# A change to a kernel

A Trainium2 kernel in raw Bass. Each change is traced through the code before it is run; then its result is given, and at the end why.

## The inputs

From the reference program:

~~~python
D_MODEL = 1024
BATCH = 1
SEQ = 256
DEPTH = 1
CHUNK = 64
N_PREV_CHUNKS = 8
BAND = N_PREV_CHUNKS + 1
D_MIX = D_MODEL
HEAD_DIM = 64
ATTN_WIDTH = D_MIX // 2
N_ATTN_HEADS = ATTN_WIDTH // HEAD_DIM
CONV_WIDTH = D_MIX // 4
CONV_K = 3
POOL_WIDTH = D_MIX - ATTN_WIDTH - CONV_WIDTH
POOL_WINDOWS = (2, 4, 8, 16)
N_POOL_GROUPS = len(POOL_WINDOWS)
POOL_GROUP = POOL_WIDTH // N_POOL_GROUPS
REL_CLIP = 128
D_IN = 3 * ATTN_WIDTH + 3 * CONV_WIDTH + POOL_WIDTH
D_FF = 4 * D_MODEL
EPS = 1e-6
NEG_INF = -1e30
DEPTH_2 = 2
MEM_DIM = D_MODEL // 4
MEM_HEADS = MEM_DIM // HEAD_DIM
MEM_LEN = 256
FOX_DIM = D_MODEL - MEM_DIM
FOX_HEADS = FOX_DIM // HEAD_DIM
CONV_DIM = D_MODEL - MEM_DIM
CONV_WIDTH_2 = 31
Q_BLOCK = 128
D_FF_2 = ((8 * D_MODEL // 3 + 127) // 128) * 128
N_EXPERTS = 8
TOP_K = 2
EXPERT_FF = 7 * D_MODEL // 2
EXPERT_BLOCK = 128
N_FOX = (DEPTH_2 + 1) // 2
N_CONV = DEPTH_2 // 2
NEG_INF_2 = -1e30
_drawn_inputs = setup_inputs
def setup_inputs(seed=0):
    out = dict(first_inputs(seed))
    for name, value in second_inputs(seed + 1).items():
        if name != "x":
            out[name + "_2"] = value
    return out
def setup_inputs(seed=0):
    import zlib
    import numpy as np
    out = dict(_drawn_inputs(seed))
    spreads = {}
    factors = {'q_norm_g': 6.065,
     'k_norm_g': 6.351,
     'rel_bias': 5.111,
     'norm_mix_2': 8.0,
     'norm_mem_2': 8.0,
     'norm_ffn_2': 5.003,
     'g_mq_2': 8.0,
     'g_mk_2': 8.0,
     'fox_g_q_2': 8.0,
     'fox_g_k_2': 8.0,
     'conv_b_in_2': 8.0,
     'conv_dw_b_2': 31.204,
     'conv_ln_g_2': 41.022,
     'conv_ln_b_2': 64.0}
    for name, (base, spread) in spreads.items():
        noise = np.random.default_rng([zlib.crc32(name.encode()), seed]).standard_normal(out[name].shape)
        drawn = base * np.exp(spread * noise) if base else spread * noise
        out[name] = __import__('jax').numpy.asarray(drawn.astype(out[name].dtype))
    for name, factor in factors.items():
        out[name] = (out[name] * factor).astype(out[name].dtype)
    return out
~~~

## The kernel

This version passes the check below. Parts that the changes do not touch are left out, as marked.

~~~python
from contextlib import ExitStack
import concourse.bass as bass
from concourse import mybir
F32 = mybir.dt.float32
F32R = mybir.dt.float32r
I32 = mybir.dt.int32
U32 = mybir.dt.uint32
ALU = mybir.AluOpType
ACT = mybir.ActivationFunctionType
AX_X = mybir.AxisListType.X
P = 128
D = 1024
KT = D // P
S = 256
NB = S // P
HD = 64
EPS = 1e-6
GRAN = 2048
NRAW = 6
NSPLIT = 3
# ... lines 21 to 24 left out
POOL_WINDOWS = (2, 4, 8, 16)
DW_K = 31
CONV_TILES = 6
PE_TAPS = 16
N_DIAG = 12
N_EXPERTS = 8
EXPERT_FF = 3584
# ... lines 32 to 37 stand in the diff
A_TILES = 12
MEM_CHUNKS = range(2, 6)
GQ0, GK0, GFQ, GFK, GMQ0, GMK0, GMQ1, GMK1 = range(8)
REL_LEN = 2 * 255 + 1
def bcast(ap, n):
    return bass.AP(ap.tensor, ap.offset, [*[list(d) for d in ap.ap], [0, n]])
def a_at(buf, name, kt, n=1):
# ... lines 45 to 85 left out
def block_kernel(nc, a, out):
# ... lines 87 to 95 left out
        for half in range(2):
# ... lines 97 to 102 left out
    eg, eu, ed = a["moe_w_gate_2"][0], a["moe_w_up_2"][0], a["moe_w_down_2"][0]
# ... lines 104 to 138 left out
    NG = len(stream)
    assert NG == at["moe"]["g"] and MOE_GRANULES % NRAW == 0 and MOE_GRANULES % NSPLIT == 0
    raw_count, seen = [], [0] * NRAW
# ... lines 142 to 147 left out
    with ctx:
        def sb(name, shape, dt=F32, stack=ctx):
            return stack.enter_context(nc.sbuf_tensor(name, shape, dt))
        def sem(name):
            return ctx.enter_context(nc.semaphore(name))
        x = sb("x", [P, NB, D])
        raw = sb("raw", [P, NRAW, GRAN])
        w_hi = sb("w_hi", [P, NSPLIT, GRAN], F32R)
        w_lo = sb("w_lo", [P, NSPLIT, GRAN], F32R)
# ... lines 157 to 164 left out
        rstd = sb("rstd", [P, 8, NB])
# ... lines 166 to 168 left out
        iota = sb("iota", [P, P])
# ... lines 170 to 239 left out
        y_sb = sb("y_sb", [P, D], stack=moes)
        zrow = sb("zrow", [P, NB, D], stack=moes)
        z_hi = sb("z_hi", [P, NB, D], F32R, stack=moes)
        z_lo = sb("z_lo", [P, NB, D], F32R, stack=moes)
        pick = sb("pick", [P, NB, P], F32R, stack=moes)
        pickg = sb("pickg", [P, NB, P], stack=moes)
        pickgT = sb("pickgT", [P, S], stack=moes)
        gain_b = sb("gain_b", [P, D], stack=moes)
        router = sb("router", [P, KT, N_EXPERTS], stack=moes)
        router_hi = sb("router_hi", [P, KT, N_EXPERTS], F32R, stack=moes)
        router_lo = sb("router_lo", [P, KT, N_EXPERTS], F32R, stack=moes)
        logit_t = sb("logit_t", [N_EXPERTS, S], stack=moes)
        logit = sb("logit", [P, NB, N_EXPERTS], stack=moes)
        top = sb("top", [P, NB, N_EXPERTS], stack=moes)
        topi = sb("topi", [P, NB, N_EXPERTS], U32, stack=moes)
        topf = sb("topf", [P, NB, N_EXPERTS], stack=moes)
        gate = sb("gate", [P, 4, NB], stack=moes)
        onehot = sb("onehot", [P, 2, NB, N_EXPERTS], stack=moes)
        chosen = sb("chosen", [P, NB, N_EXPERTS], stack=moes)
        rank = sb("rank", [P, NB, 2 * N_EXPERTS + 1], stack=moes)
        gates = sb("gates", [P, NB, 2 * N_EXPERTS], stack=moes)
        count = sb("count", [P, 2], stack=moes)
        n_items = sb("n_items", [P, 1], I32, stack=moes)
        moes.close()
        bank = [ctx.enter_context(nc.psum_tensor(f"bank{i}", [P, 512], F32)) for i in range(8)]
        rel_rows_dram = nc.dram_tensor("rel_rows_dram", (REL_HEADS, REL_LEN + 1), F32, kind="Internal").ap()
        rel_band_dram = nc.dram_tensor("rel_band_dram", (REL_HEADS, P, 384), F32, kind="Internal").ap()
        x_in = [sem(f"x_in{h}") for h in range(2)]
        raw_in = [sem(f"raw_in{i}") for i in range(NRAW)]
        hi_made, lo_made, w_used = sem("hi_made"), sem("lo_made"), sem("w_used")
        start_in, mem_in, const_in, early_in, l1_in, l2_in, moe_in = (
            sem(n) for n in ("start_in", "mem_in", "const_in", "early_in", "l1_in", "l2_in", "moe_in"))
        rel_in, rel_ext, rel_out, rel_band, rel_back = (
            sem(n) for n in ("rel_in", "rel_ext", "rel_out", "rel_band", "rel_back"))
        pool_zero, mask_made = sem("pool_zero"), sem("mask_made")
        ss_made, rstd_made = sem("ss_made"), sem("rstd_made")
        kv_act, kv_dve = sem("kv_act"), sem("kv_dve")
        t_psum, t_act, t_dve = sem("t_psum"), sem("t_act"), sem("t_dve")
        j_act, j_dve, x_upd = sem("j_act"), sem("j_dve"), sem("x_upd")
        sq_made, qss_made, qroot_made, qk_made = (sem(n) for n in ("sq_made", "qss_made", "qroot_made", "qk_made"))
        s_psum, s_sb, s_max, s_exp = sem("s_psum"), sem("s_sb"), sem("s_max"), sem("s_exp")
        p_psum, p_sb, o_psum, o_sb = sem("p_psum"), sem("p_sb"), sem("o_psum"), sem("o_sb")
        y_made, m_made, pool_psum, cp_hi, cp_lo = (sem(n) for n in ("y_made", "m_made", "pool_psum", "cp_hi", "cp_lo"))
        f_made, silu_made, h_made = sem("f_made"), sem("silu_made"), sem("h_made")
        lf_x, lf_ln, lf_made, lf_hi_made, lf_lo_made, c_psum, c_sb, dec_psum, dec_sb = (
            sem(n) for n in ("lf_x", "lf_ln", "lf_made", "lf_hi_made", "lf_lo_made", "c_psum", "c_sb", "dec_psum", "dec_sb"))
        diag_made, tap_used, dw_acc = sem("diag_made"), sem("tap_used"), sem("dw_acc")
        mu_psum, cent_made, sqc_made, var_psum, sd_made, ln_made, silu2 = (
            sem(n) for n in ("mu_psum", "cent_made", "sqc_made", "var_psum", "sd_made", "ln_made", "silu2"))
        ln_hi, ln_lo = sem("ln_hi"), sem("ln_lo")
        z_made, zhi_made, zlo_made, gap_made, router_hi_made, router_lo_made, r_sb, rt_psum, r_psum, g_exp, ch_made, rk_psum, items_made = (
            sem(n) for n in ("z_made", "zhi_made", "zlo_made", "gap_made", "router_hi_made", "router_lo_made", "r_sb", "rt_psum", "r_psum", "g_exp", "ch_made", "rk_psum", "items_made"))
        pickg_made, pick_made, y_act, y_dve, sc_psum = sem("pickg_made"), sem("pick_made"), sem("y_act"), sem("y_dve"), sem("sc_psum")
        act_own, dve_own, pool_own = sem("act_own"), sem("dve_own"), sem("pool_own")
        out_done = sem("out_done")
        def raw_at(g, n):
            return raw[:, g % NRAW, 0:n]
        def n_el(g):
            return stream[g][1] * stream[g][2]
        def act_steps(t):
            return sum(k in "ab" for k in tkinds[:t + 1])
        def dve_steps(t):
# ... lines 302 to 307 left out
        LOADS = dict(
            const=[(hcol[0:HD, :], a["g_heads"]),
                   (hcol[HD:P, :], a["g_heads"]), (negtri[:], a["c_negtri"]), (iota[:], a["c_iota"]),
                   (pr[:], a["c_masks"])],
            early=[(invcnt[:], a["c_invcnt"]), (cw[:], a["conv_w"]), (pscale[:], a["pool_scale"])],
            l1=[(fb[:], bass.AP(a["fox_b_f_2"].tensor, 0, [[0, P], [1, FOX_HEADS]]))],
            l2=[(cb_in[:], a["conv_b_in_2"]), (dw[:], a["conv_dw_2"]), (dwb[:], a["conv_dw_b_2"]),
                (lng[:], a["conv_ln_g_2"]), (lnb[:], a["conv_ln_b_2"])],
            moe=[(router[:], a["moe_router_2"][0].rearrange("(t p) e -> p t e", p=P)),
                 (gain_b[:], bass.AP(a["norm_ffn_2"].tensor, D, [[0, P], [1, D]]))],
# ... lines 318 to 328 left out
        at_x = dict(norm2=4, ff0=4, nmix0=8, nffn0=12, ff1=12, nmix1=16, nffn1=20, moe=20)
# ... lines 330 to 334 left out
        def _(sp):
            sp.dma_start(ident[:], a["c_ident"]).then_inc(start_in, 16)
            sp.dma_start(gcol[:], a["g_norms"]).then_inc(start_in, 16)
            for h in range(2):
                sp.dma_start(x[:, :, h * 512:(h + 1) * 512], tokens(a["x"][0])[:, :, h * 512:(h + 1) * 512])\
                    .then_inc(x_in[h], 16)
            for g, (parts, kts, n) in enumerate(stream):
                if g >= NRAW:
                    sp.wait_ge(lo_made, g - NRAW + 1)
                if len(parts) == 1:
                    sp.dma_start(raw_at(g, kts * n).rearrange("p (t n) -> p t n", t=kts), parts[0])\
                        .then_inc(raw_in[g % NRAW], 16)
                else:
# ... lines 348 to 371 stand in the diff
            sp.wait_ge(items_made, 1)
            items = sp.value_load(n_items[0:1, 0:1], min_val=N_EXPERTS, max_val=2 * N_EXPERTS)
# ... lines 374 to 379 stand in the diff
            sp.wait_ge(out_done, 16 * NB)
        @block.gpsimd
        def _(pool):
            pool.memset(pool_w[:], 0.0).then_inc(pool_zero, 1)
            own = [1]
            pool.memset(mhalf[:], -0.5).then_inc(pool_own, 1)
            def roots(mean, sums, count, width, done):
                own[0] += 1
                pool.tensor_scalar(mean, sums, 1.0 / count, EPS, ALU.mult, ALU.add).then_inc(pool_own, 1)
                pool.wait_ge(pool_own, own[0])
                pool.tensor_tensor(done, mean, mhalf[:, 0:width], ALU.pow)\
                    .then_inc(rstd_made if count == D else qroot_made, 1)
            def norm(n):
                pool.wait_ge(ss_made, 2 * (n + 1))
                roots(ms[:, n, :], ss[:, n, :], D, NB, rstd[:, n, :])
# ... lines 395 to 403 left out
                norm(n)
            heads_norm(2, FOX_HEADS)
            heads_norm(3, FOX_HEADS)
            heads_norm(4, MEM_HEADS)
            heads_norm(5, MEM_HEADS)
            for n in (NFFN0, NMEM1, NMIX1):
                norm(n)
# ... lines 411 to 416 stand in the diff
                if base is None:
                    if t >= 2:
                        if tkinds[t - 2] in "bd":
                            pe.wait_ge(t_dve, dve_steps(t - 2))
                        else:
                            pe.wait_ge(t_act, act_steps(t - 2))
                    b = bank[6 + t % 2]
                for k, src in enumerate(sources):
# ... lines 425 to 433 left out
            def across(g, n, lhs, kt0, outs, first, last, middle=None):
                slot = g % NSPLIT
                for kk in range(4):
                    if kk == 2 and middle is not None:
                        middle()
                    wh = w_hi[:, slot, kk * n:(kk + 1) * n]
                    wl = w_lo[:, slot, kk * n:(kk + 1) * n]
                    for b, o in enumerate(outs):
                        mm = parts3([o], lhs(0, kt0 + kk, b), lhs(1, kt0 + kk, b), [wh], [wl],
                                    first and kk == 0, last and kk == 3)
                mm.then_inc(w_used, 1)
            def down(g, lhs, kt0, outs, first, last):
                slot = g % NSPLIT
                for kk in range(2):
                    wh = [w_hi[:, slot, kk * D + h * 512:kk * D + (h + 1) * 512] for h in range(2)]
                    wl = [w_lo[:, slot, kk * D + h * 512:kk * D + (h + 1) * 512] for h in range(2)]
                    for b, o in enumerate(outs):
                        mm = parts3(o, lhs(0, kt0 + kk, b), lhs(1, kt0 + kk, b), wh, wl,
                                    first and kk == 0, last and kk == 1)
                mm.then_inc(w_used, 1)
            def a_tile(name):
                return lambda part, kt, b: a_at((a_hi, a_lo)[part], name, kt)[:, 0, b * P:(b + 1) * P]
            def norm_t(name, half, src, made, count):
                pe.wait_ge(made, count)
# ... lines 458 to 464 left out
            def job(j, g, n, name, norm, middle):
                outs = [bank[2 * (j % 2) + b][:, 0:n] for b in range(NB)]
                for half in range(2):
                    if norm:
                        norm_ready(name, half)
                    pe.wait_ge(lo_made, g + half + 1)
# ... lines 471 to 479 left out
            def out_jobs(stage, mixed, name):
                j, g = at[stage]["j"], at[stage]["g"]
                for k in range(2):
# ... lines 483 to 485 left out
                    for half in range(2):
                        if k == 1 and half == 1:
                            x_t(name, 0)
                        pe.wait_ge(lo_made, g + 2 * k + half + 1)
                        across(g + 2 * k + half, 512, a_tile(mixed), 4 * half, outs, half == 0, half == 1)
            def mem_half(g, half, middle=None):
                pe.wait_ge(lo_made, g + 1)
# ... lines 493 to 581 left out
            for c in range(FF0_CHUNKS + 1):
                ups = [bank[4 + b][:] for b in range(NB)]
                if c < FF0_CHUNKS:
                    if c >= 1:
                        pe.wait_ge(f_made, 2 * c)
                    pe.wait_ge(lo_made, g + 1)
# ... lines 588 to 599 left out
                if c < FF0_CHUNKS:
                    pe.wait_ge(lo_made, g + 1)
# ... lines 602 to 605 left out
                if c >= 1:
# ... lines 607 to 609 left out
                    for k in range(2):
                        pe.wait_ge(lo_made, g + 1)
# ... lines 612 to 657 left out
            for c in range(FF1_CHUNKS + 1):
                ups = [bank[4 + b][:] for b in range(NB)]
                if c < FF1_CHUNKS:
                    if c >= 1:
                        pe.wait_ge(h_made, 2 * c)
                    pe.wait_ge(lo_made, g + 1)
# ... lines 664 to 673 left out
                if c < FF1_CHUNKS:
                    pe.wait_ge(lo_made, g + 1)
# ... lines 676 to 679 left out
                if c >= 1:
# ... lines 681 to 683 left out
                    pe.wait_ge(lo_made, g + 1)
# ... lines 685 to 773 left out
            items = pe.value_load(n_items[0:1, 0:1], min_val=N_EXPERTS, max_val=2 * N_EXPERTS)
# ... lines 775 to 833 left out
        def _(act):
# ... lines 835 to 837 left out
            def chained(ins):
                own[0] += 1
                ins.then_inc(act_own, 1)
                act.wait_ge(act_own, own[0])
            def hi(g):
                act.wait_ge(raw_in[g % NRAW], raw_count[g])
                if g >= NSPLIT:
                    act.wait_ge(w_used, g - NSPLIT + 1)
                n = n_el(g)
                act.activation(w_hi[:, g % NSPLIT, 0:n], raw_at(g, n), ACT.Copy).then_inc(hi_made, 1)
# ... lines 848 to 853 left out
            def t_hi(t, dst, scales=(1.0, 1.0)):
                act.wait_ge(t_psum, t + 1)
                src = bank[6 + t % 2]
                if scales[0] == 1.0:
                    act.activation(dst, src[:].rearrange("p (k s) -> p k s", k=2), ACT.Copy).then_inc(t_act, 1)
                else:
                    act.activation(dst[:, 0, :], src[:, 0:S], ACT.Copy, scale=scales[0])
                    act.activation(dst[:, 1, :], src[:, S:2 * S], ACT.Copy, scale=scales[1]).then_inc(t_act, 1)
# ... lines 862 to 876 left out
            def out_norm(stage, name, n):
# ... lines 878 to 881 left out
                act.wait_ge(w_used, g + 3)
# ... lines 883 to 885 left out
            def mem_out(stage, name, n, m, dst):
# ... lines 887 to 891 left out
                act.wait_ge(w_used, g + 1)
                act.wait_ge(rstd_made, m + 1)
                act.activation(dst, bank[4][:], ACT.Copy, scale=rstd[:, m, 0:1]).then_inc(kv_act, 1)
                squares(n, x, squares_ff)
                act.wait_ge(rstd_made, n + 1)
            def copy_out(j, g_end, dst, n):
                act.wait_ge(w_used, g_end + 1)
                act.activation(dst, bank[2 * (j % 2)][:, 0:dst.shape[-1]], ACT.Copy, scale=rstd[:, n, 0:1]).then_inc(j_act, 1)
            def exps(first, todo, before=None):
                for i in range(len(todo) + 1):
# ... lines 902 to 916 left out
                    if i >= 1:
# ... lines 918 to 921 left out
                        act.activation(pT[:, (i - 1) % 2, 0:n], bank[2 + (i - 1) % 2][:, 0:n], ACT.Copy).then_inc(p_sb, 1)
# ... lines 923 to 927 left out
            def t_copy(t, dst, gain=None):
                act.wait_ge(t_psum, t + 1)
                src = bank[6 + t % 2][:].rearrange("p (k s) -> p k s", k=2)
                if gain is None:
                    act.activation(dst, src, ACT.Copy).then_inc(t_act, 1)
                else:
                    act.activation(dst, src, ACT.Copy, scale=hcol[:, gain:gain + 1]).then_inc(t_act, 1)
# ... lines 935 to 949 left out
            act.wait_ge(rstd_made, 1)
            for k in range(5):
# ... lines 952 to 962 left out
                if k == 3:
                    act.wait_ge(rel_band, 16)
                    act.dma_start(relT[:], rel_band_dram.rearrange("h p m -> p h m")).then_inc(rel_back, 16)
                    act.activation(ident_r[:], ident[:], ACT.Copy).then_inc(mask_made, 1)
                    act.wait_ge(const_in, 16 * len(LOADS["const"]))
                    act.activation(mask_r[:], pr[:], ACT.Copy).then_inc(mask_made, 1)
# ... lines 969 to 983 left out
            act.wait_ge(w_used, at["out0"]["g"])
            act.wait_ge(y_made, 1)
            act.activation(a_at(a_hi, "mix0", 4, 2), yT[:], ACT.Copy).then_inc(cp_hi, 1)
            act.wait_ge(pool_psum, 1)
            act.activation(a_at(a_hi, "mix0", 6)[:, 0, :], bank[0][:, 0:S], ACT.Copy, scale=pscale[:, 0:1])
            act.activation(a_at(a_hi, "mix0", 7)[:, 0, :], bank[0][:, S:2 * S], ACT.Copy, scale=pscale[:, 1:2]).then_inc(cp_hi, 1)
# ... lines 990 to 994 left out
            act.wait_ge(rstd_made, NORM2 + 1)
            t = at["ff0"]["t"]
            for c in range(FF0_CHUNKS + 1):
# ... lines 998 to 1007 left out
                if c < FF0_CHUNKS:
                    hi_to(first + 3)
                    act.wait_ge(w_used, first + 2)
# ... lines 1011 to 1017 left out
            for k, (c0, n) in enumerate(FOX_JOBS):
# ... lines 1019 to 1029 left out
                if k == 3:
                    act.activation(negtri_r[:], negtri[:], ACT.Copy)
                    act.wait_ge(lf_made, 1)
                    act.activation(lf_hi[:], lf[:, 3], ACT.Copy).then_inc(lf_hi_made, 1)
# ... lines 1034 to 1041 left out
            for k in range(FOX_HEADS // 2):
                act.wait_ge(dec_psum, k + 1)
                act.activation(decay[:, 2 * k:2 * k + 2, :], bank[4 + (k + 1) % 2][:].rearrange("p (k s) -> p k s", k=2),
                               ACT.Copy).then_inc(dec_sb, 1)
# ... lines 1046 to 1057 left out
            act.wait_ge(w_used, at["out1"]["g"])
# ... lines 1059 to 1063 left out
            act.wait_ge(rstd_made, NFFN0 + 1)
            t = at["ff1"]["t"]
            for c in range(FF1_CHUNKS + 1):
# ... lines 1067 to 1075 left out
                if c < FF1_CHUNKS:
                    hi_to(first + 3)
                    act.wait_ge(w_used, first + 2)
                    for b in range(NB):
                        act.activation(f_sb[:, c % 2, b, 256:512], bank[4 + b][:, 0:256], ACT.Silu,
                                       scale=rstd[:, NFFN0, b:b + 1]).then_inc(silu_made, 1)
# ... lines 1082 to 1096 left out
            act.wait_ge(l2_in, 16 * len(LOADS["l2"]))
# ... lines 1098 to 1109 left out
            def diagonals(k):
                for i in range(PE_TAPS):
# ... lines 1112 to 1114 left out
                    act.activation(diag[:, n % N_DIAG, :], ident[:], ACT.Copy, scale=dw[:, k, i:i + 1]).then_inc(diag_made, 1)
# ... lines 1116 to 1118 left out
            act.wait_ge(w_used, at["out2"]["g"])
# ... lines 1120 to 1125 left out
            for k in range(CONV_TILES):
                act.wait_ge(ln_made, k + 1)
                act.activation(dwq[:, k, :], dwy[:, k, :], ACT.Silu, scale=lng[:, k:k + 1], bias=lnb[:, k:k + 1])\
                    .then_inc(silu2, 1)
                if k % 2 == 1:
                    act.wait_ge(silu2, k + 1)
                    act.activation(a_at(a_hi, "mix2", k - 1, 2), dwq[:, k - 1:k + 1, :], ACT.Copy).then_inc(ln_hi, 1)
            act.wait_ge(w_used, at["out2"]["g"] + 1)
            for dst, src in LOADS["moe"]:
                act.dma_start(dst, src).then_inc(moe_in, 16)
# ... lines 1136 to 1145 stand in the diff
            def y_out():
                act.activation(y_sb[:, 0:512], bank[0][:], ACT.Copy).then_inc(y_act, 1)
            for k in range(2):
                act.wait_ge(t_psum, TM + k + 1)
                xg_hi_out(k, bank[6 + (TM + k) % 2])
            act.wait_ge(items_made, 1)
            items = act.value_load(n_items[0:1, 0:1], min_val=N_EXPERTS, max_val=2 * N_EXPERTS)
            with act.Fori(0, items) as i:
                def e_hi(k):
                    g = NG + k
                    act.wait_ge(raw_in[g % NRAW], i * (16 * (MOE_GRANULES // NRAW)) + (seen[g % NRAW] + 16 * (1 + (k // NRAW))))
                    act.wait_ge(w_used, i * MOE_GRANULES + (g - NSPLIT + 1))
                    act.activation(w_hi[:, g % NSPLIT, :], raw_at(g, GRAN), ACT.Copy).then_inc(hi_made, 1)
                def step_in(k):
                    act.wait_ge(t_psum, i * MOE_TSTEPS + (TM + 2 + k + 1))
                def chunk_hi(c):
                    step_in(CHUNK_STEP[c])
# ... lines 1163 to 1173 stand in the diff
                        k += 1
                    if c == PICKG_CHUNK:
                        step_in(PICKG_STEP)
                        act.activation(pickgT[:, 0:P], bank[6 + (TM + PICKG_STEP) % 2][:, 0:P], ACT.Copy).then_inc(t_act, 1)
                    if 1 <= c < MOE_CHUNKS:
                        chunk_hi(c)
                    if c < MOE_CHUNKS:
                        act.wait_ge(w_used, i * MOE_GRANULES + (NG + moe_first(c) + 2))
                        gb = bank[4] if c % 2 == 0 else bank[2]
                        act.activation(mf_sb[:, c % 2, 0, :], gb[:], ACT.Silu).then_inc(silu_made, 1)
                    if c == GATHER_CHUNK:
                        while k <= moe_first(c) + 5:
                            e_hi(k)
                            k += 1
                        for kk in range(2):
# ... lines 1189 to 1196 stand in the diff
            done = [0]
            def chained(ins):
                own[0] += 1
                ins.then_inc(dve_own, 1)
                dve.wait_ge(dve_own, own[0])
            def lo(g):
                dve.wait_ge(hi_made, g + 1)
                n = n_el(g)
                dve.tensor_tensor(w_lo[:, g % NSPLIT, 0:n], raw_at(g, n), w_hi[:, g % NSPLIT, 0:n].bitcast(F32),
                                  ALU.subtract).then_inc(lo_made, 1)
            def lo_to(g):
                while done[0] <= min(g, NG - 1):
                    lo(done[0])
                    done[0] += 1
            def t_lo(t, dst, hi_part, scales=(1.0, 1.0)):
                dve.wait_ge(t_act, act_steps(t))
                src = bank[6 + t % 2]
                if scales[0] == 1.0:
                    dve.tensor_tensor(dst, src[:].rearrange("p (k s) -> p k s", k=2), hi_part.bitcast(F32),
                                      ALU.subtract).then_inc(t_dve, 1)
                else:
                    for k in range(2):
                        ins = dve.scalar_tensor_tensor(dst[:, k, :], src[:, k * S:(k + 1) * S], scales[k],
                                                       hi_part[:, k, :].bitcast(F32), ALU.mult, ALU.subtract)
# ... lines 1221 to 1232 left out
            def copy_out(j, g_end, dst, n):
                dve.wait_ge(w_used, g_end + 1)
                dve.tensor_scalar(dst, bank[2 * (j % 2) + 1][:, 0:dst.shape[-1]], rstd[:, n, 1:2], None, ALU.mult)\
                    .then_inc(j_dve, 1)
            def add_out(stage, name, n):
                for k in range(2):
                    j, g_end = at[stage]["j"] + k, at[stage]["g"] + 2 * k + 1
                    lo_to(g_end + (3, 2)[k])
                    dve.wait_ge(w_used, g_end + 1)
                    for b in range(NB):
                        xs = x[:, b, k * 512:(k + 1) * 512]
                        dve.tensor_tensor(xs, xs, bank[2 * (j % 2) + b][:], ALU.add).then_inc(x_upd, 1)
                    norm_lo(name, n, k)
                dve.wait_ge(rstd_made, n + 1)
            def add_acc(stage, name, n, m, dst):
                g = at[stage]["g"]
                lo_to(g + 1)
                dve.wait_ge(w_used, g)
                for h in range(2):
                    for b in range(NB):
                        xs = x[:, b, h * 512:(h + 1) * 512]
                        dve.tensor_tensor(xs, xs, bank[2 * b + h][:], ALU.add).then_inc(x_upd, 1)
# ... lines 1255 to 1257 left out
                dve.wait_ge(w_used, g + 1)
                dve.wait_ge(rstd_made, m + 1)
                dve.tensor_scalar(dst, bank[5][:], rstd[:, m, 1:2], None, ALU.mult).then_inc(kv_dve, 1)
                lo_to(g + 3)
                dve.wait_ge(rstd_made, n + 1)
# ... lines 1263 to 1268 left out
            def scale_heads(q, src, c0, nh):
                dve.wait_ge(qroot_made, q + 1)
                for b in range(NB):
                    v = src[:, b, c0:c0 + nh * HD].rearrange("p (h d) -> p h d", d=HD)
                    ins = dve.tensor_tensor(v, v, bcast(qss[:, 2, b * nh:(b + 1) * nh], HD), ALU.mult)
                ins.then_inc(qk_made, 1)
            def softmax_sides(first, todo, mixcol, between=None):
                for i in range(len(todo) + 2):
                    if i < len(todo):
# ... lines 1278 to 1283 left out
                        if kind == 0:
                            for b in range(NB):
                                c0, n = P * (1 - b), keys(kind, b)
                                ins = dve.tensor_tensor(sc[:, i % 2, b, 0:n], src[:, b, 0:n], relT[:, hh, c0:c0 + n], ALU.add)
# ... lines 1288 to 1290 left out
                        elif kind == 1:
                            for b in range(NB):
                                n = keys(kind, b)
                                ins = dve.scalar_tensor_tensor(sc[:, i % 2, b, 0:n], src[:, b, 0:n], negc[:, b, hh:hh + 1],
# ... lines 1295 to 1305 left out
                    if i >= 2:
# ... lines 1307 to 1310 left out
                        for b in range(NB):
                            c0 = mixcol + (i - 2) * HD
                            dve.tensor_scalar(mix[:, b, c0:c0 + HD], bank[4 + k][:, b * HD:(b + 1) * HD],
                                              rinv[:, (i - 2) % 4, b:b + 1], None, ALU.mult).then_inc(o_sb, 1)
# ... lines 1315 to 1323 left out
            dve.wait_ge(rstd_made, 1)
            for k in range(5):
# ... lines 1326 to 1328 left out
                if k == 0:
                    dve.wait_ge(const_in, 16 * len(LOADS["const"]))
# ... lines 1331 to 1345 left out
            dve.wait_ge(early_in, 16 * (len(LOADS["early"]) + 4))
            dve.wait_ge(t_act, act_steps(t + 3))
            def conv_tap(i):
                if i == 0:
                    chained(dve.tensor_tensor(zT[:, :, CONV_K - 1:], gcT, hiT, ALU.mult))
                for k in range(2):
# ... lines 1352 to 1354 left out
                    else:
                        ins = dve.scalar_tensor_tensor(yT[:, k, :], z, cw[:, k, i:i + 1], yT[:, k, :], ALU.mult, ALU.add)
                chained(ins)
                if i == CONV_K - 1:
                    dve.tensor_tensor(yT[:], yT[:], gbT, ALU.mult).then_inc(y_made, 1)
            def pool_window(n):
# ... lines 1361 to 1368 left out
                if n == len(POOL_WINDOWS) - 1:
                    dve.tensor_tensor(mT, mT, uT[:, :, 16:], ALU.subtract).then_inc(m_made, 1)
# ... lines 1371 to 1378 left out
            dve.tensor_tensor(a_at(a_lo, "mix0", 4, 2), yT[:], a_at(a_hi, "mix0", 4, 2).bitcast(F32), ALU.subtract).then_inc(cp_lo, 1)
            dve.wait_ge(cp_hi, 2)
            for k in range(2):
                ins = dve.scalar_tensor_tensor(a_at(a_lo, "mix0", 6 + k)[:, 0, :], bank[0][:, k * S:(k + 1) * S], pscale[:, k:k + 1],
# ... lines 1383 to 1399 left out
            for k, (c0, n) in enumerate(FOX_JOBS):
# ... lines 1401 to 1403 left out
                if k == 0:
# ... lines 1405 to 1407 left out
                    for b in range(NB):
                        ins = dve.tensor_tensor(lf[:, 0, b, :], proj1[:, b, c0:c0 + n], fb[:], ALU.add)
                    chained(ins)
                    dve.scalar_tensor_tensor(lf[:, 1], lf[:, 0], -1.0, lf[:, 0], ALU.mult, ALU.max).then_inc(lf_x, 1)
                if k == 2:
                    dve.wait_ge(lf_ln, 1)
                    dve.scalar_tensor_tensor(lf[:, 3], lf[:, 0], 0.0, lf[:, 2], ALU.min, ALU.subtract).then_inc(lf_made, 1)
                if k == 3:
                    sum_heads(2, FOX_HEADS)
                if k == 4:
                    dve.wait_ge(lf_hi_made, 1)
                    dve.tensor_tensor(lf_lo[:], lf[:, 3], lf_hi[:].bitcast(F32), ALU.subtract).then_inc(lf_lo_made, 1)
# ... lines 1420 to 1441 left out
            for c in range(FF1_CHUNKS + 1):
# ... lines 1443 to 1448 left out
                if c < FF1_CHUNKS:
                    lo_to(first + 3)
                    for b in range(NB):
                        dve.wait_ge(silu_made, 2 * c + b + 1)
                        dve.scalar_tensor_tensor(f_sb[:, c % 2, b, 0:256], bank[4 + b][:, 256:512],
                                                 rstd[:, NFFN0, b:b + 1], f_sb[:, c % 2, b, 256:512],
                                                 ALU.mult, ALU.mult).then_inc(h_made, 1)
# ... lines 1456 to 1466 left out
            dve.wait_ge(l2_in, 16 * len(LOADS["l2"]))
# ... lines 1468 to 1471 left out
            for k in range(3):
                dve.wait_ge(t_act, act_steps(t + 2 * k))
                dve.wait_ge(t_psum, t + 2 * k + 2)
                for m in range(2):
                    ch = 2 * k + m
                    ins = dve.scalar_tensor_tensor(glu[:, ch, DW_K - 1:], bank[6 + (t + 2 * k + 1) % 2][:, m * S:(m + 1) * S],
                                                   cb_in[:, ch:ch + 1], sig[:, m, :], ALU.add, ALU.mult)
# ... lines 1479 to 1481 left out
            def add_taps(k):
                return dve.tensor_tensor(dwy[:, k, :], dwy[:, k, :], bank[6 + k % 2][:, 0:S], ALU.add)
            def other_taps(k):
                for i in range(PE_TAPS, DW_K):
                    u, y = glu[:, k, i:i + S], (dwy[:, k, :], stat[:, 0, :])[(i - PE_TAPS) % 2]
                    if i == PE_TAPS:
                        ins = dve.tensor_scalar(y, u, dw[:, k, i:i + 1], dwb[:, k:k + 1], ALU.mult, ALU.add)
                    elif i == PE_TAPS + 1:
                        ins = dve.tensor_scalar(y, u, dw[:, k, i:i + 1], None, ALU.mult)
                    else:
                        dve.wait_ge(dve_own, own[0] - 1)
                        ins = dve.scalar_tensor_tensor(y, u, dw[:, k, i:i + 1], y, ALU.mult, ALU.add)
# ... lines 1494 to 1496 left out
                chained(dve.tensor_tensor(dwy[:, k, :], dwy[:, k, :], stat[:, 0, :], ALU.add))
# ... lines 1498 to 1504 left out
            for k in range(CONV_TILES):
                dve.tensor_tensor(dwy[:, k, :], dwy[:, k, :], bank[0][:, 0:S], ALU.subtract).then_inc(cent_made, 1)
# ... lines 1507 to 1509 left out
            chained(dve.reciprocal(stat[:, 2, :], stat[:, 1, :]))
            dve.wait_ge(cent_made, CONV_TILES)
            for k in range(CONV_TILES):
                dve.tensor_tensor(dwy[:, k, :], dwy[:, k, :], stat[:, 2, :], ALU.mult).then_inc(ln_made, 1)
            for k in range(0, CONV_TILES, 2):
                dve.wait_ge(ln_hi, k // 2 + 1)
                dve.tensor_tensor(a_at(a_lo, "mix2", k, 2), dwq[:, k:k + 2, :], a_at(a_hi, "mix2", k, 2).bitcast(F32),
                                  ALU.subtract).then_inc(ln_lo, 1)
# ... lines 1518 to 1534 stand in the diff
            for b in range(NB):
# ... lines 1536 to 1549 stand in the diff
            chained(dve.tensor_tensor(gate[:, 3, :], gate[:, 1, :], gate[:, 2, :], ALU.mult))
            for b in range(NB):
                chained(dve.tensor_scalar(gates[:, b, 0:N_EXPERTS], onehot[:, 0, b, :], gate[:, 2, b:b + 1], None, ALU.mult))
# ... lines 1553 to 1573 stand in the diff
            def y_out():
                dve.tensor_copy(y_sb[:, 512:D], bank[1][:]).then_inc(y_dve, 1)
            def add_y(n):
                b, half = n // 2, n % 2
                xs = x[:, b, half * 512:(half + 1) * 512]
                dve.tensor_tensor(xs, xs, bank[2 - 2 * b + half][:], ALU.add).then_inc(x_upd, 1)
            for k in range(2):
                dve.wait_ge(t_act, TA + k + 1)
                xg_lo_out(k, bank[6 + (TM + k) % 2])
            dve.wait_ge(items_made, 1)
            items = dve.value_load(n_items[0:1, 0:1], min_val=N_EXPERTS, max_val=2 * N_EXPERTS)
            with dve.Fori(0, items) as i:
                def e_lo(k):
                    g = NG + k
                    dve.wait_ge(hi_made, i * MOE_GRANULES + (g + 1))
                    dve.tensor_tensor(w_lo[:, g % NSPLIT, :], raw_at(g, GRAN), w_hi[:, g % NSPLIT, :].bitcast(F32),
                                      ALU.subtract).then_inc(lo_made, 1)
                def step_hi(k):
                    dve.wait_ge(t_act, i * MOE_TSTEPS + (TA + 2 + k + 1))
                def chunk_lo(c):
                    step_hi(CHUNK_STEP[c])
# ... lines 1595 to 1605 stand in the diff
                        k += 1
                    if c == 0:
                        for n in range(4):
                            dve.wait_ge(sc_psum, i * 4 + (n + 1))
                            add_y(n)
                    if c == PICKG_CHUNK - 1:
                        for b in range(NB):
                            ins = dve.tensor_scalar(pickg[:, b, :], iota[:], rank[:, b, bass.ds(i, 1)],
                                                    gates[:, b, bass.ds(i, 1)], ALU.is_equal, ALU.mult)
                        ins.then_inc(pickg_made, 1)
                    if c == PICKG_CHUNK:
                        step_hi(PICKG_STEP)
                        dve.tensor_copy(pickgT[:, P:S], bank[6 + (TM + PICKG_STEP) % 2][:, P:S]).then_inc(t_dve, 1)
                    if c == GATHER_CHUNK - 1:
                        for b in range(NB):
                            ins = dve.tensor_scalar(pick[:, b, :], iota[:], rank[:, b, bass.ds(i + 1, 1)], None, ALU.is_equal)
                        ins.then_inc(pick_made, 1)
                    if 1 <= c < MOE_CHUNKS:
                        chunk_lo(c)
                    if c < MOE_CHUNKS:
                        while k <= min(moe_first(c) + 5, MOE_GRANULES - 1):
                            e_lo(k)
                            k += 1
                        ub = bank[5] if c % 2 == 0 else bank[3]
                        dve.wait_ge(silu_made, i * MOE_CHUNKS + (SM + c + 1))
                        dve.wait_ge(w_used, i * MOE_GRANULES + (NG + moe_first(c) + 4))
                        dve.tensor_tensor(mf_sb[:, c % 2, 1, :], mf_sb[:, c % 2, 0, :], ub[:], ALU.mult).then_inc(h_made, 1)
                    if c == GATHER_CHUNK:
                        for kk in range(2):
# ... lines 1635 to 1642 stand in the diff
def kernel(**inputs):
    import numpy as np
    from concourse import bacc
    from concourse.bass_utils import run_bass_kernel_spmd
    v = {name: np.ascontiguousarray(array) for name, array in inputs.items()}
    def cols(array, tiles):
        r = array.reshape(*array.shape[:-1], tiles, P)
# ... lines 1650 to 1681 left out
    a = {name: nc.dram_tensor(f"in_{name}", array.shape, F32, kind="ExternalInput").ap()
         for name, array in arrays.items()}
    out = nc.dram_tensor("out", (1, S, D), F32, kind="ExternalOutput").ap()
    block_kernel(nc, a, out)
    r = run_bass_kernel_spmd(nc, [{f"in_{name}": array for name, array in arrays.items()}], core_ids=[0])
    return r.results[0]["out"]
~~~

## The check

Each version is built for the chip and then run in the instruction-level simulator with its race detector on. The run must end, and the outputs must be finite and agree with the reference within bounds. A version can fail by a data race, a semaphore race, a deadlock, NaN or inf, wrong values, a read of memory that it has not written, or a refusal by the build. The simulator fills memory that was never written with NaN and refuses most reads of bytes that still belong to an earlier tile. The race detector takes semaphore waits and drains, with what follows from them, as order. Queue order serves between TensorE's matmuls and transposes, except in the row-tile case below; on another engine it does not order a compute instruction's write after an earlier compute instruction's read, whatever the distance. It also counts as data races, when nothing orders them, two engines on one PSUM bank and 32-partition quadrant, reads included; two matmuls from different row tiles of one tiling mode into one bank and quadrant; and two Pool instructions in which different Q7 cores both read or both write the same 16 partitions, the cores being counted from each operand's start partition. A wait on an engine's compute instruction covers its earlier compute instructions. Most reads of SBUF or PSUM bytes last written under another tensor's name are refused, padding included.

## Change 1, to the kernel above

~~~diff
--- before.py
+++ after.py
@@ -32,6 +32,7 @@
 MOE_CHUNKS = EXPERT_FF // 512
 MOE_GRANULES = 6 * MOE_CHUNKS
 MOE_TSTEPS = 3 + MOE_CHUNKS
+AHEAD = 3
 PICKG_CHUNK, GATHER_CHUNK = 3, MOE_CHUNKS - 1
 NORM1, NORM2, NMEM0, NMIX0, NFFN0, NMEM1, NMIX1, NFFN1 = range(8)
 A_STAGES = ("norm1", "mix0", "norm2", "nmix0", "mix1", "nffn0", "nmix1", "mix2", "nffn1")
@@ -348,24 +349,24 @@
                     dst = raw_at(g, kts * n).rearrange("p (t u n) -> p t u n", t=kts, u=2)
                     for u in range(2):
                         sp.dma_start(dst[:, :, u, :], parts[u]).then_inc(raw_in[g % NRAW], 16)
+            def load(i, k, src, kts):
+                g = NG + k
+                sp.wait_ge(lo_made, i * MOE_GRANULES + (g - NRAW + 1))
+                sp.dma_start(raw_at(g, GRAN).rearrange("p (t n) -> p t n", t=kts),
+                             src.rearrange("a (t p) n -> p (a t) n", p=P)).then_inc(raw_in[g % NRAW], 16)
             def load_expert(i):
                 e = i % N_EXPERTS
-                def load(k, src, kts):
-                    g = NG + k
-                    sp.wait_ge(lo_made, i * MOE_GRANULES + (g - NRAW + 1))
-                    sp.dma_start(raw_at(g, GRAN).rearrange("p (t n) -> p t n", t=kts),
-                                 src.rearrange("a (t p) n -> p (a t) n", p=P)).then_inc(raw_in[g % NRAW], 16)
                 for c in range(MOE_CHUNKS + 1):
                     k = moe_first(c)
                     if c < MOE_CHUNKS:
                         for m, w in enumerate((eg, eu)):
                             for half in range(2):
-                                load(k, w[bass.ds(e, 1), half * 512:(half + 1) * 512, c * 512:(c + 1) * 512], 4)
+                                load(i, k, w[bass.ds(e, 1), half * 512:(half + 1) * 512, c * 512:(c + 1) * 512], 4)
                                 k += 1
                     if c >= 1:
                         for half in range(2):
                             r0 = (c - 1) * 512 + half * 256
-                            load(k, ed[bass.ds(e, 1), r0:r0 + 256, :], 2)
+                            load(i, k, ed[bass.ds(e, 1), r0:r0 + 256, :], 2)
                             k += 1
             with sp.Fori(0, N_EXPERTS) as i:
                 load_expert(i)
@@ -374,6 +375,8 @@
             with sp.If(items - N_EXPERTS):
                 with sp.Fori(N_EXPERTS, 2 * N_EXPERTS) as i:
                     load_expert(i)
+            for k, (w, half) in enumerate(((eg, 0), (eg, 1), (eu, 0))[:AHEAD]):
+                load(items, k, w[0:1, half * 512:(half + 1) * 512, 0:512], 4)
             for b in range(NB):
                 sp.wait_ge(x_upd, items * 4 + (at_x["moe"] + 2 * (b + 1)))
                 sp.dma_start(out[0, b * P:(b + 1) * P, :], x[:, b, :]).then_inc(out_done, 16)
@@ -411,6 +414,11 @@
             heads_norm(6, MEM_HEADS)
             heads_norm(7, MEM_HEADS)
             norm(NFFN1)
+            pool.wait_ge(rstd_made, NFFN1 + 1)
+            pool.wait_ge(moe_in, 16 * len(LOADS["moe"]))
+            for b in range(NB):
+                pool.scalar_tensor_tensor(zrow[:, b, :], x[:, b, :], rstd[:, NFFN1, b:b + 1], gain_b[:], ALU.mult, ALU.mult)\
+                    .then_inc(z_made, 1)
         @block.tensor
         def _(pe):
             def tstep(t, sources, base=None):
@@ -1136,10 +1144,18 @@
             act.wait_ge(moe_in, 16 * len(LOADS["moe"]))
             act.activation(router_hi[:], router[:], ACT.Copy).then_inc(router_hi_made, 1)
             out_norm("out2", "nffn1", NFFN1)
+            def first_hi(k):
+                g = NG + k
+                act.wait_ge(raw_in[g % NRAW], seen[g % NRAW] + 16)
+                act.wait_ge(w_used, g - NSPLIT + 1)
+                act.activation(w_hi[:, g % NSPLIT, :], raw_at(g, GRAN), ACT.Copy).then_inc(hi_made, 1)
+            first_hi(0)
             act.wait_ge(z_made, 2)
             act.activation(z_hi[:], zrow[:], ACT.Copy).then_inc(zhi_made, 1)
             act.wait_ge(gap_made, 1)
             act.activation(gate[:, 1, :], gate[:, 0, :], ACT.Exp).then_inc(g_exp, 1)
+            for k in range(1, AHEAD):
+                first_hi(k)
             def xg_hi_out(k, src):
                 act.activation(xg_hi[:, 4 * k:4 * k + 4, :], src[:].rearrange("p (k s) -> p k s", k=4), ACT.Copy)\
                     .then_inc(t_act, 1)
@@ -1163,11 +1179,7 @@
                     act.activation(mf_hi[:, (c - 1) % 2, :, :],
                                    bank[6 + (TM + CHUNK_STEP[c]) % 2][:].rearrange("p (k s) -> p k s", k=4), ACT.Copy)\
                         .then_inc(t_act, 1)
-                for k in range(2):
-                    e_hi(k)
-                act.wait_ge(w_used, i * MOE_GRANULES + NG)
-                y_out()
-                k = 2
+                k = AHEAD
                 for c in range(MOE_CHUNKS + 1):
                     while k <= min(moe_first(c) + (3 if c < MOE_CHUNKS else 1), MOE_GRANULES - 1):
                         e_hi(k)
@@ -1189,8 +1201,11 @@
                             step_in(GATHER_STEP + kk)
                             xg_hi_out(kk, bank[6 + (TM + GATHER_STEP + kk) % 2])
                         chunk_hi(c + 1)
-            act.wait_ge(w_used, items * MOE_GRANULES + NG)
-            y_out()
+                for k in range(AHEAD):
+                    if k == AHEAD - 1:
+                        act.wait_ge(w_used, i * MOE_GRANULES + (NG + MOE_GRANULES))
+                        y_out()
+                    e_hi(MOE_GRANULES + k)
         @block.vector
         def _(dve):
             own = [0]
@@ -1518,17 +1533,10 @@
             dve.wait_ge(router_hi_made, 1)
             dve.tensor_tensor(router_lo[:], router[:], router_hi[:].bitcast(F32), ALU.subtract).then_inc(router_lo_made, 1)
             add_out("out2", "nffn1", NFFN1)
-            dve.wait_ge(moe_in, 16 * len(LOADS["moe"]))
-            for b in range(NB):
-                dve.scalar_tensor_tensor(zrow[:, b, :], x[:, b, :], rstd[:, NFFN1, b:b + 1], gain_b[:], ALU.mult, ALU.mult)\
-                    .then_inc(z_made, 1)
             dve.wait_ge(r_psum, 1)
             dve.tensor_copy(logit_t[:], bank[4][0:N_EXPERTS, 0:S]).then_inc(r_sb, 1)
             dve.wait_ge(rt_psum, 1)
-            for b in range(NB):
-                ins = dve.tensor_scalar(logit[:, b, :], bank[5][:, b * N_EXPERTS:(b + 1) * N_EXPERTS],
-                                        rstd[:, NFFN1, b:b + 1], None, ALU.mult)
-            chained(ins)
+            chained(dve.tensor_copy(logit[:], bank[5][:, 0:NB * N_EXPERTS].rearrange("p (b e) -> p b e", b=NB)))
             for b in range(NB):
                 ins = dve.max(top[:, b, :], logit[:, b, :])
             chained(ins)
@@ -1536,14 +1544,38 @@
                 ins = dve.max_index(topi[:, b, :], top[:, b, :], logit[:, b, :])
             chained(ins)
             chained(dve.tensor_copy(topf[:], topi[:]))
-            dve.tensor_tensor(gate[:, 0, :], top[:, :, 1], top[:, :, 0], ALU.subtract).then_inc(gap_made, 1)
             for b in range(NB):
                 for m in range(2):
                     ins = dve.tensor_scalar(onehot[:, m, b, :], iota[:, 0:N_EXPERTS], topf[:, b, m:m + 1], None, ALU.is_equal)
             chained(ins)
             dve.tensor_tensor(chosen[:], onehot[:, 0], onehot[:, 1], ALU.add).then_inc(ch_made, 1)
+            chained(dve.tensor_tensor(gate[:, 1, :], top[:, :, 1], top[:, :, 0], ALU.subtract))
+            dve.tensor_tensor(gate[:, 0, :], gate[:, 1, :], rstd[:, NFFN1, :], ALU.mult).then_inc(gap_made, 1)
+            def first_lo(k):
+                g = NG + k
+                dve.wait_ge(hi_made, g + 1)
+                dve.tensor_tensor(w_lo[:, g % NSPLIT, :], raw_at(g, GRAN), w_hi[:, g % NSPLIT, :].bitcast(F32),
+                                  ALU.subtract).then_inc(lo_made, 1)
+            first_lo(0)
+            dve.wait_ge(rk_psum, 1)
+            dve.wait_ge(ch_made, 1)
+            chained(dve.scalar_tensor_tensor(rank[:, :, 0:N_EXPERTS],
+                                             bank[4][:, 0:NB * N_EXPERTS].rearrange("p (b e) -> p b e", b=NB), -1.0,
+                                             chosen[:], ALU.mult, ALU.mult))
+            chained(dve.tensor_scalar(rank[:, :, 0:N_EXPERTS], rank[:, :, 0:N_EXPERTS], -1.0, None, ALU.add))
+            for b in range(NB):
+                ins = dve.tensor_scalar(pick[:, b, :], iota[:], rank[:, b, 0:1], None, ALU.is_equal)
+            ins.then_inc(pick_made, 1)
             dve.wait_ge(zhi_made, 1)
             dve.tensor_tensor(z_lo[:], zrow[:], z_hi[:].bitcast(F32), ALU.subtract).then_inc(zlo_made, 1)
+            chained(dve.tensor_reduce(count[:, 0:1], bank[4][:, 16:24], AX_X, ALU.min))
+            chained(dve.tensor_scalar(count[:, 1:2], count[:, 0:1], -float(P), float(N_EXPERTS), ALU.is_lt, ALU.mult))
+            dve.tensor_scalar(n_items[:], count[:, 1:2], float(N_EXPERTS), None, ALU.add).then_inc(items_made, 1)
+            chained(dve.tensor_scalar(rank[:, :, N_EXPERTS:2 * N_EXPERTS], rank[:, :, 0:N_EXPERTS], -float(P), None, ALU.add))
+            chained(dve.memset(rank[:, :, 2 * N_EXPERTS:], -1.0))
+            dve.memset(pickgT[:], 0.0)
+            dve.memset(y_sb[:, 0:512], 0.0).then_inc(y_act, 1)
+            dve.memset(y_sb[:, 512:D], 0.0).then_inc(y_dve, 1)
             dve.wait_ge(g_exp, 1)
             chained(dve.tensor_scalar(gate[:, 2, :], gate[:, 1, :], 1.0, None, ALU.add))
             chained(dve.reciprocal(gate[:, 2, :], gate[:, 2, :]))
@@ -1553,21 +1585,8 @@
                 chained(dve.scalar_tensor_tensor(gates[:, b, 0:N_EXPERTS], onehot[:, 1, b, :], gate[:, 3, b:b + 1],
                                                  gates[:, b, 0:N_EXPERTS], ALU.mult, ALU.add))
             chained(dve.tensor_copy(gates[:, :, N_EXPERTS:], gates[:, :, 0:N_EXPERTS]))
-            dve.wait_ge(rk_psum, 1)
-            dve.wait_ge(ch_made, 1)
-            chained(dve.scalar_tensor_tensor(rank[:, :, 0:N_EXPERTS],
-                                             bank[4][:, 0:NB * N_EXPERTS].rearrange("p (b e) -> p b e", b=NB), -1.0,
-                                             chosen[:], ALU.mult, ALU.mult))
-            chained(dve.tensor_scalar(rank[:, :, 0:N_EXPERTS], rank[:, :, 0:N_EXPERTS], -1.0, None, ALU.add))
-            chained(dve.tensor_scalar(rank[:, :, N_EXPERTS:2 * N_EXPERTS], rank[:, :, 0:N_EXPERTS], -float(P), None, ALU.add))
-            for b in range(NB):
-                ins = dve.tensor_scalar(pick[:, b, :], iota[:], rank[:, b, 0:1], None, ALU.is_equal)
-            ins.then_inc(pick_made, 1)
-            chained(dve.memset(rank[:, :, 2 * N_EXPERTS:], -1.0))
-            dve.memset(pickgT[:], 0.0)
-            chained(dve.tensor_reduce(count[:, 0:1], bank[4][:, 16:24], AX_X, ALU.min))
-            chained(dve.tensor_scalar(count[:, 1:2], count[:, 0:1], -float(P), float(N_EXPERTS), ALU.is_lt, ALU.mult))
-            dve.tensor_scalar(n_items[:], count[:, 1:2], float(N_EXPERTS), None, ALU.add).then_inc(items_made, 1)
+            for k in range(1, AHEAD):
+                first_lo(k)
             def xg_lo_out(k, src):
                 dve.tensor_tensor(xg_lo[:, 4 * k:4 * k + 4, :], src[:].rearrange("p (k s) -> p k s", k=4),
                                   xg_hi[:, 4 * k:4 * k + 4, :].bitcast(F32), ALU.subtract).then_inc(t_dve, 1)
@@ -1595,11 +1614,7 @@
                     dve.tensor_tensor(mf_lo[:, (c - 1) % 2, :, :],
                                       bank[6 + (TM + CHUNK_STEP[c]) % 2][:].rearrange("p (k s) -> p k s", k=4),
                                       mf_hi[:, (c - 1) % 2, :, :].bitcast(F32), ALU.subtract).then_inc(t_dve, 1)
-                for k in range(2):
-                    e_lo(k)
-                dve.wait_ge(w_used, i * MOE_GRANULES + NG)
-                y_out()
-                k = 2
+                k = AHEAD
                 for c in range(MOE_CHUNKS + 1):
                     while k <= min(moe_first(c) + (3 if c < MOE_CHUNKS else 1), MOE_GRANULES - 1):
                         e_lo(k)
@@ -1635,8 +1650,11 @@
                             step_hi(GATHER_STEP + kk)
                             xg_lo_out(kk, bank[6 + (TM + GATHER_STEP + kk) % 2])
                         chunk_lo(c + 1)
-            dve.wait_ge(w_used, items * MOE_GRANULES + NG)
-            y_out()
+                for k in range(AHEAD):
+                    if k == AHEAD - 1:
+                        dve.wait_ge(w_used, i * MOE_GRANULES + (NG + MOE_GRANULES))
+                        y_out()
+                    e_lo(MOE_GRANULES + k)
             for n in range(4):
                 dve.wait_ge(sc_psum, items * 4 + (n + 1))
                 add_y(n)
~~~

### Trace

1. Hunks in order.
 - `AHEAD = 3` is new.
 - SP: `load` is lifted out and takes `i`. Three extra loads run after the `If`, touching `raw`, `raw_in` and `lo_made`.
 - Pool: `zrow` is now produced here, with reads of `x`, `rstd`, `gain_b` and increments of `z_made`.
 - ACT: `first_hi(0..2)` run before the loop, the loop starts at `k = AHEAD`, and its tail makes granules 42 to 44 with `y_out` inside.
 - DVE: the `zrow` block is removed, `logit` is left unscaled, and the gap is scaled by `rstd` instead.
 - DVE: rank, pick and count move earlier, `y_sb` is memset with `y_act`/`y_dve`, and `first_lo` and a matching loop tail are added.

2. SP loads. MOE_CHUNKS is 7, so MOE_GRANULES is 42, and both 42 % 6 and 42 % 3 are 0. `load(items, k, ...)` waits `lo_made >= items*42 + NG + k - 5`. That means the lo of the granule six earlier, the last holder of the raw slot, is done, and lo itself followed hi through `hi_made`. With items = 8 and k = 0 the wait is NG + 331, which DVE reaches within item 7. The source `w[0:1, half*512:(half+1)*512, 0:512]` has the same shape as the `bass.ds(e, 1)` slice and lies within bounds. `items` already fed `items * 4` on SP. The slots are filled in the same order as before.

3. `raw_in` targets. `first_hi(k)` waits `seen + 16`, which equals the loop formula with i = 0 and k // 6 = 0. The tail `e_hi(42)` waits `i*112 + seen + 16*(1+7)`, or `(i+1)*112 + seen + 16`, the target that granule 0 of the next item had. For i = 7 and items = 8 that fill is SP's extra load. Each slot's next DMA waits on lo of the current one, so two fills of one semaphore are never in flight together.

4. Are granules skipped or doubled? Before the loop 0, 1, 2 are made. In the loop k starts at 3. At c = 0 the bound is 3. At c = 6, `moe_first(6)` is 34, giving 37 and then 39 from the gather lines. At c = 7 the bound is 41. The tail makes 42, 43, 44, the next item's 0, 1, 2. DVE goes through the same numbers, so `hi_made` and `lo_made` stay contiguous.

5. Reuse of the `w_hi` slots. `e_hi(42+k)` waits `w_used >= i*42 + NG + 40 + k`: k = 0 needs granule 39 consumed, k = 1 granule 40, k = 2 granule 41. Those are exactly the former holders of the three slots. Before the loop, `first_hi(0)` needs NG-2, `first_hi(2)` needs NG. DVE's write of `w_lo` follows `hi_made`, hence the same PE release. In the last item the extra granules are made and never multiplied; nothing waits for their use.

6. Could the early conversion deadlock? ACT's `first_hi(0)` depends on SP's first expert load, which depends only on `lo_made` up to NG-5, and on PE's out2. DVE's `first_lo(0)` sits before the `rk_psum` wait and needs only that. DVE then waits `zhi_made`, which needs `z_made` from Pool. ACT's exp needs `gap_made`, already issued before `first_lo(0)`. The final `first_lo(1)` and `(2)` need ACT past exp and out2 finished. No edge returns. PE's own waits before its rank matmul are left out; `pick_made` and `zlo_made` swap order on DVE, and the gather needs both.

7. Pool `zrow`. Its `rstd_made >= 8` is met by Pool's own last pow, which followed `ss_made` 16, and that followed every out2 `x_upd`. So `x` is final and `rstd[:, 7]` has landed. `moe_in >= 32` covers both DMAs, `gain_b` included. Operands are SBUF, start at partition 0, and each core keeps to its own 16 partitions. The overlaid bytes of `zrow` were last used by attention work that precedes `ss_made` and out2's PE work. The Trainium skill bars Pool only from PSUM here; it does not list a refusal of this op. A later DVE write of `x` in `add_y` comes after `zhi_made`, hence after Pool's read.

8. Routing values. `rstd` is positive, so the order of unscaled logits is the same. `gate[:, 1]` takes the unscaled difference, chained, and `gate[:, 0]` multiplies it by `rstd[:, NFFN1, :]`, [P, 2] by [P, 2]. ACT overwrites `gate[:, 1]` with the exp only after `gap_made`, which is the instruction that read it. DVE reads the exp after `g_exp`. The values are unchanged.

9. Bank 4 is read later for the count. Does PE write it first? The expert gates use bank 4 inside PE's loop, whose trip count comes from `n_items`; DVE increments `items_made` after the count reduction has read bank 4. PE's gather writes banks 6 and 7. The line with PE's wait on `items_made` is not printed, but `value_load` needs the value.

10. `items_made` now fires before `rank[:, :, 8:16]`, `pickgT`, `y_sb` and `gates`. Who might read these early? `rank` and `gates` are read only by DVE, behind chained waits. `pickgT` is zeroed before the `y_sb` memsets that increment `y_act` and `y_dve`, so a PE scatter that waits for these is behind it. ACT's later write of `pickgT` follows a transpose of `pickg`, made after `pickg_made`, which is later DVE work. The left-out scatter lines must wait on the y semaphores, as y is otherwise unsynchronised.

11. Counts of y. Formerly y_out number i+1 came in trip i, plus one after the loop: items + 1. Now the memset gives 1 and each tail one more: items + 1, with the same value before scatter i. Zero y with zero `pickgT` adds zero in trip 0. `y_act` has two incrementing engines. ACT's first increment waits `w_used >= NG + 42`, which PE issues after its trip-0 scatter wait, so no wait of 1 can be met by it.

12. y banks. The tail y_out waits for all 42 granules, so banks 0 and 1 are complete, and PE's earlier scatter has read the old `y_sb`. The next scatter, which writes banks 0 to 3, is held by y. In trip 0, those banks' last printed reader is DVE's `add_out`, before the memsets.

13. DVE hazards from the moves. `pick` reads `rank[:, b, 0:1]` after a chained write. The later writes of rank columns 8 to 16 are other bytes, and a chained wait on the count lies between. `n_items` reads a chained `count`. The memset of `y_sb` overlays bytes of earlier stages; `zhi_made` and `rk_psum` put ACT and PE past them.

14. Weighing. No printed line gives a fault. The riskiest new access is Pool's read of `x` and write of `zrow`, closed by `pool.wait_ge(rstd_made, NFFN1 + 1)` with the `moe_in` wait. Residual doubt lies in the unseen PE lines and the Pool op's legality. The forecast is that it passes.

Verdict before the run: it passes the check (chance of passing: 82 in 100).

### Result

The version was refused by the build.

~~~text
ValueError: I-984: Engine Pool is invalid for TensorScalarPtr instruction. Must be DVE. A scalar_tensor_tensor runs only on the Vector engine (DVE), and the compiler refuses the program. Use nc.vector.scalar_tensor_tensor
  line 1703, in kernel: block_kernel(nc, a, out)
  line 384, in block_kernel: @block.gpsimd
  line 420, in _: pool.scalar_tensor_tensor(zrow[:, b, :], x[:, b, :], rstd[:, NFFN1, b:b + 1], gain_b[:], ALU.mult, ALU.mult)\
~~~

## Trying a fix

The build refuses `pool.scalar_tensor_tensor(zrow[:, b, :], ...)` at line 420: I-984 says Pool is invalid for TensorScalarPtr and a scalar_tensor_tensor runs only on the Vector engine. Change 1 moved this product from the DVE block, where it was legal, into the Pool block; step 7 took its legality for granted. Dependencies do not enter into the refusal. The repair can form `x * rstd * gain_b` on Pool with an instruction already used there, `tensor_tensor`. One product over both blocks takes `rstd` through `bcast`; the second multiplies by `gain_b` and keeps two increments of `z_made`. The second reads what the first wrote, so a wait on `pool_own` stands between. Returning it to DVE would undo the purpose. No other printed Pool line uses scalar_tensor_tensor.

~~~diff
--- before.py
+++ after.py
@@ -417,6 +417,9 @@
             pool.wait_ge(rstd_made, NFFN1 + 1)
             pool.wait_ge(moe_in, 16 * len(LOADS["moe"]))
+            own[0] += 1
+            pool.tensor_tensor(zrow[:], x[:], bcast(rstd[:, NFFN1, :], D), ALU.mult).then_inc(pool_own, 1)
+            pool.wait_ge(pool_own, own[0])
             for b in range(NB):
-                pool.scalar_tensor_tensor(zrow[:, b, :], x[:, b, :], rstd[:, NFFN1, b:b + 1], gain_b[:], ALU.mult, ALU.mult)\
+                pool.tensor_tensor(zrow[:, b, :], zrow[:, b, :], gain_b[:], ALU.mult)\
                     .then_inc(z_made, 1)
         @block.tensor
~~~

Pool already runs `tensor_tensor`, and `bcast` gives `rstd` the shape [P, NB, D] of `x` and `zrow`. The order of the two products is unchanged. `own[0]` counts the added increment, the wait orders the in-place product, and `z_made` still reaches 2. All operands start at partition 0. The remaining risks are a Pool limit on the zero-step operand and a fault in the other moved lines that the refusal hid; both look smaller than the chance of a pass. Chance of passing: 83 in 100.

The patched version passed the check.

The pass confirms that the build takes Pool's `tensor_tensor` with the zero-step `bcast` operand, and that order and values hold in the simulator; the patched version was not run on a chip. The patch cures the fault for the check. It gives up the single instruction: Pool makes two passes over `zrow` with a wait between. The other printed place is the DVE block, where the product stood, at the cost of that move.

## Why change 1 failed

The deciding rule is one of engine legality: a `scalar_tensor_tensor` is an instruction of the Vector engine alone. It comes from the build's message. Before the change the product was issued as `dve.scalar_tensor_tensor`, on the engine that takes it, and that protected the lines. The build stopped at the moved call, so no wait or value of the failing version was exercised.

On a chip. The build refuses this version, so no program exists and nothing reaches a chip.

The trace in hindsight. Step 7 went wrong. It took what it read as the absence of a listed refusal for permission, having checked only order, memory and partitions.

The printed code gave a warning. Every printed `scalar_tensor_tensor` in the earlier kernel is issued as `dve.`, while the printed Pool compute is `memset`, `tensor_scalar` and `tensor_tensor`; the new line is the first of its kind on Pool. That pattern does not prove the rule, but it marks the call as the riskiest new one. Step 14 said that no printed line gives a fault, which the new call disproves. It named this very access, then declared it closed by `pool.wait_ge(rstd_made, NFFN1 + 1)` with the `moe_in` wait, which order data and say nothing about engine legality; it kept the Pool op's legality only as a residual doubt and still forecast a pass.

Step 8 also ends too strongly with "The values are unchanged". Scaling the difference by `rstd` equals the old difference of scaled logits in exact arithmetic, but the fp32 roundings can differ. The check compares within bounds, and the patched version keeps this form and passed.

Two counts in the trace hold. With `moe_first(6)` taken as 34, step 4's bound is 37 at c = 6 and then 39 from the gather lines. Step 11's items + 1 increments of y agree with the printed lines, and the patched version, which leaves those lines as they were, passed.

To carry over. When a change moves an instruction to another engine, check that the engine accepts that instruction before checking its order: `scalar_tensor_tensor` runs only on the Vector engine, so such a call must either stay there or be recast as ops that other engines take.
